# MLA query projection: interleaving the last norm statistic with the first query tiles, and an earlier start for the rotary matmuls

A Trainium2 kernel in raw Bass, reviewed for correctness before it was run.

## The reference

~~~python
import math
import jax, jax.numpy as jnp
from jax import lax
import numpy as np
D_MODEL = 1024
BATCH = 1
SEQ = 512
DEPTH = 2
DEC_BATCH = 8
DEC_SEQ = 4
PAST_LEN = 4096
PAGE_SIZE = 128
N_A_LAYERS = DEPTH // 2
N_B_LAYERS = DEPTH - N_A_LAYERS
GLA_HEADS = 4
GLA_DK = (D_MODEL // 2) // GLA_HEADS
GLA_DV = D_MODEL // GLA_HEADS
GLA_GATE_RANK = 16
GLA_GATE_TEMP = 16.0
GLA_CHUNK = 64
MLA_HEADS = 8
MLA_NOPE = 128
MLA_ROPE = 64
MLA_V = 128
MLA_Q_RANK = 384
MLA_KV_RANK = 256
ROPE_THETA = 10000.0
Q_BLOCK = 128
FFN_DIM = 2816
CONV_W = 3
EPS = 1e-6
kernel_name = 'yoco_gla_mla_convffn_step'
def rmsnorm(x, g):
    xf = x.astype(jnp.float32)
    y = xf * lax.rsqrt(jnp.mean(xf * xf, axis=-1, keepdims=True) + EPS)
    return (y * g.astype(jnp.float32)).astype(x.dtype)
def rope(x, pos):
    half = x.shape[-1] // 2
    inv = ROPE_THETA ** (-jnp.arange(half, dtype=jnp.float32) / half)
    ang = pos.astype(jnp.float32)[:, None] * inv[None, :]
    ang = ang.reshape((ang.shape[0],) + (1,) * (x.ndim - 3) + (half,))
    cos, sin = jnp.cos(ang), jnp.sin(ang)
    xf = x.astype(jnp.float32)
    x1, x2 = xf[..., :half], xf[..., half:]
    return jnp.concatenate([x1 * cos - x2 * sin, x2 * cos + x1 * sin], axis=-1).astype(x.dtype)
def gla_recurrence(q, k, v, lg, s0):
    B, T, H, _ = q.shape
    C = math.gcd(T, GLA_CHUNK)
    N = T // C
    def to_chunks(a):
        return a.reshape(B, N, C, H, a.shape[-1]).transpose(1, 0, 3, 2, 4).astype(jnp.float32)
    tril = jnp.tril(jnp.ones((C, C), dtype=bool))
    def step(S, inp):
        qc, kc, vc, gc = inp
        b = jnp.cumsum(gc, axis=2)
        b_last = b[:, :, -1:, :]
        qe = qc * jnp.exp(b)
        ke = kc * jnp.exp(-b)
        A = jnp.where(tril, jnp.einsum('bhtk,bhsk->bhts', qe, ke), 0.0)
        o = jnp.einsum('bhts,bhsv->bhtv', A, vc) + jnp.einsum('bhtk,bhkv->bhtv', qe, S)
        S_new = jnp.swapaxes(jnp.exp(b_last), -1, -2) * S + jnp.einsum(
            'bhsk,bhsv->bhkv', kc * jnp.exp(b_last - b), vc)
        return S_new, o
    S, o = lax.scan(step, s0.astype(jnp.float32), (to_chunks(q), to_chunks(k), to_chunks(v), to_chunks(lg)))
    o = o.transpose(1, 0, 3, 2, 4).reshape(B, T, H, v.shape[-1])
    return o.astype(v.dtype), S
def gla_mixer(h, s0, w_q, w_k, w_v, w_gk1, w_gk2, b_gk, w_r, g_norm, w_o):
    B, T, _ = h.shape
    q = (h @ w_q).reshape(B, T, GLA_HEADS, GLA_DK) * (GLA_DK ** -0.5)
    k = (h @ w_k).reshape(B, T, GLA_HEADS, GLA_DK)
    v = (h @ w_v).reshape(B, T, GLA_HEADS, GLA_DV)
    lg = jax.nn.log_sigmoid(((h @ w_gk1) @ w_gk2 + b_gk).astype(jnp.float32)) / GLA_GATE_TEMP
    lg = lg.reshape(B, T, GLA_HEADS, GLA_DK)
    o, s_new = gla_recurrence(q, k, v, lg, s0)
    o = rmsnorm(o, g_norm) * jax.nn.silu((h @ w_r).reshape(B, T, GLA_HEADS, GLA_DV))
    return o.reshape(B, T, GLA_HEADS * GLA_DV) @ w_o, s_new
def mla_attend(q_abs, q_rope, ckv, kr, q_pos, k_pos):
    B, T, H, R = q_abs.shape
    qb = math.gcd(T, Q_BLOCK)
    nb = T // qb
    scale = (MLA_NOPE + MLA_ROPE) ** -0.5
    def blocks(a):
        return jnp.moveaxis(a.reshape((B, nb, qb) + a.shape[2:]), 1, 0)
    def one_block(args):
        qa, qr, qp = args
        s = (jnp.einsum('bqhr,bkr->bhqk', qa, ckv) + jnp.einsum('bqhd,bkd->bhqk', qr, kr)).astype(jnp.float32) * scale
        s = jnp.where((k_pos[None, :] <= qp[:, None])[None, None], s, -jnp.inf)
        pr = jax.nn.softmax(s, axis=-1).astype(ckv.dtype)
        return jnp.einsum('bhqk,bkr->bqhr', pr, ckv)
    o = lax.map(one_block, (blocks(q_abs), blocks(q_rope), q_pos.reshape(nb, qb)))
    return jnp.moveaxis(o, 0, 1).reshape(B, T, H, R)
def mla_mixer(h, q_pos, k_pos, ckv_all, kr_all, w_dq, q_norm, w_uq, w_uk, w_uv, w_o):
    B, T, _ = h.shape
    cq = rmsnorm(h @ w_dq, q_norm)
    q = (cq @ w_uq).reshape(B, T, MLA_HEADS, MLA_NOPE + MLA_ROPE)
    q_nope = q[..., :MLA_NOPE]
    q_rope = rope(q[..., MLA_NOPE:], q_pos)
    q_abs = jnp.einsum('bthn,rhn->bthr', q_nope, w_uk)
    o_lat = mla_attend(q_abs, q_rope, ckv_all, kr_all, q_pos, k_pos)
    o = jnp.einsum('bthr,rhv->bthv', o_lat, w_uv).reshape(B, T, MLA_HEADS * MLA_V)
    return o @ w_o
def conv_ffn(h, buf, w_gate, w_up, conv_w, conv_b, w_down):
    T = h.shape[1]
    u = h @ w_gate
    upad = jnp.concatenate([buf.astype(u.dtype), u], axis=1)
    c = conv_b + sum(conv_w[j] * upad[:, j:j + T] for j in range(CONV_W))
    y = (jax.nn.gelu(c) * (h @ w_up)) @ w_down
    return y, upad[:, -(CONV_W - 1):]
def trunk(x, gla_s0, conv_s0, past_ckv, past_kr, p):
    B, T, _ = x.shape
    n_past = past_ckv.shape[1]
    q_pos = n_past + jnp.arange(T, dtype=jnp.int32)
    k_pos = jnp.arange(n_past + T, dtype=jnp.int32)
    gla_states, conv_bufs = [], []
    ckv_new = kr_new = ckv_all = kr_all = None
    for l in range(DEPTH):
        h = rmsnorm(x, p['norm_mix_pre'][l])
        if l < N_A_LAYERS:
            mix, s_new = gla_mixer(h, gla_s0[l], p['gla_w_q'][l], p['gla_w_k'][l], p['gla_w_v'][l],
                                   p['gla_w_gk1'][l], p['gla_w_gk2'][l], p['gla_b_gk'][l],
                                   p['gla_w_r'][l], p['gla_norm'][l], p['gla_w_o'][l])
            gla_states.append(s_new)
        else:
            if l == N_A_LAYERS:
                hk = rmsnorm(x, p['mla_kv_src_norm'])
                ckv_new = rmsnorm(hk @ p['mla_w_dkv'], p['mla_kv_norm'])
                kr_new = rope(hk @ p['mla_w_kr'], q_pos)
                ckv_all = jnp.concatenate([past_ckv.astype(ckv_new.dtype), ckv_new], axis=1)
                kr_all = jnp.concatenate([past_kr.astype(kr_new.dtype), kr_new], axis=1)
            j = l - N_A_LAYERS
            mix = mla_mixer(h, q_pos, k_pos, ckv_all, kr_all, p['mla_w_dq'][j], p['mla_q_norm'][j],
                            p['mla_w_uq'][j], p['mla_w_uk'], p['mla_w_uv'], p['mla_w_o'][j])
        x = x + rmsnorm(mix, p['norm_mix_post'][l])
        h = rmsnorm(x, p['norm_ffn_pre'][l])
        f, buf = conv_ffn(h, conv_s0[l], p['ffn_w_gate'][l], p['ffn_w_up'][l], p['ffn_conv_w'][l],
                          p['ffn_conv_b'][l], p['ffn_w_down'][l])
        conv_bufs.append(buf)
        x = x + rmsnorm(f, p['norm_ffn_post'][l])
    return x, jnp.stack(gla_states), jnp.stack(conv_bufs), ckv_new, kr_new
def setup_inputs(seed: int = 0) -> dict:
    key = jax.random.key(seed)
    ks = iter(jax.random.split(key, 48))
    f32 = jnp.float32
    def nrm(shape, fan_in):
        return jax.random.normal(next(ks), shape, f32) * (fan_in ** -0.5)
    def gain(shape):
        return 1.0 + 0.05 * jax.random.normal(next(ks), shape, f32)
    n_pages = PAST_LEN // PAGE_SIZE
    n_used = DEC_BATCH * n_pages
    n_pool = n_used + max(1, n_used // 4)
    D, F = D_MODEL, FFN_DIM
    out = {}
    out['x_prompt'] = jax.random.normal(next(ks), (BATCH, SEQ, D), f32)
    out['x_sample'] = jax.random.normal(next(ks), (DEC_BATCH, DEC_SEQ, D), f32)
    out['state_gla'] = 0.5 * jax.random.normal(next(ks), (N_A_LAYERS, DEC_BATCH, GLA_HEADS, GLA_DK, GLA_DV), f32)
    out['state_ffn_conv'] = jax.random.normal(next(ks), (DEPTH, DEC_BATCH, CONV_W - 1, F), f32)
    out['cache_ckv'] = jax.random.normal(next(ks), (n_pool, PAGE_SIZE, MLA_KV_RANK), f32)
    out['cache_krope'] = jax.random.normal(next(ks), (n_pool, PAGE_SIZE, MLA_ROPE), f32)
    out['page_table'] = jax.random.permutation(next(ks), n_pool)[:n_used].reshape(DEC_BATCH, n_pages).astype(jnp.int32)
    out['norm_mix_pre'] = gain((DEPTH, D))
    out['norm_mix_post'] = gain((DEPTH, D))
    out['norm_ffn_pre'] = gain((DEPTH, D))
    out['norm_ffn_post'] = gain((DEPTH, D))
    out['ffn_w_gate'] = nrm((DEPTH, D, F), D)
    out['ffn_w_up'] = nrm((DEPTH, D, F), D)
    out['ffn_conv_w'] = nrm((DEPTH, CONV_W, F), CONV_W)
    out['ffn_conv_b'] = 0.02 * jax.random.normal(next(ks), (DEPTH, F), f32)
    out['ffn_w_down'] = nrm((DEPTH, F, D), F)
    A = N_A_LAYERS
    out['gla_w_q'] = nrm((A, D, GLA_HEADS * GLA_DK), D)
    out['gla_w_k'] = nrm((A, D, GLA_HEADS * GLA_DK), D)
    out['gla_w_v'] = nrm((A, D, GLA_HEADS * GLA_DV), D)
    out['gla_w_gk1'] = nrm((A, D, GLA_GATE_RANK), D)
    out['gla_w_gk2'] = nrm((A, GLA_GATE_RANK, GLA_HEADS * GLA_DK), GLA_GATE_RANK)
    out['gla_b_gk'] = 0.1 * jax.random.normal(next(ks), (A, GLA_HEADS * GLA_DK), f32)
    out['gla_w_r'] = nrm((A, D, GLA_HEADS * GLA_DV), D)
    out['gla_norm'] = gain((A, GLA_DV))
    out['gla_w_o'] = nrm((A, GLA_HEADS * GLA_DV, D), GLA_HEADS * GLA_DV)
    Bn = N_B_LAYERS
    out['mla_kv_src_norm'] = gain((D,))
    out['mla_w_dkv'] = nrm((D, MLA_KV_RANK), D)
    out['mla_kv_norm'] = gain((MLA_KV_RANK,))
    out['mla_w_kr'] = nrm((D, MLA_ROPE), D)
    out['mla_w_uk'] = nrm((MLA_KV_RANK, MLA_HEADS, MLA_NOPE), MLA_KV_RANK)
    out['mla_w_uv'] = nrm((MLA_KV_RANK, MLA_HEADS, MLA_V), MLA_KV_RANK)
    out['mla_w_dq'] = nrm((Bn, D, MLA_Q_RANK), D)
    out['mla_q_norm'] = gain((Bn, MLA_Q_RANK))
    out['mla_w_uq'] = nrm((Bn, MLA_Q_RANK, MLA_HEADS * (MLA_NOPE + MLA_ROPE)), MLA_Q_RANK)
    out['mla_w_o'] = nrm((Bn, MLA_HEADS * MLA_V, D), MLA_HEADS * MLA_V)
    return out
def reference(x_prompt, x_sample, state_gla, state_ffn_conv, cache_ckv, cache_krope, page_table,
              norm_mix_pre, norm_mix_post, norm_ffn_pre, norm_ffn_post,
              ffn_w_gate, ffn_w_up, ffn_conv_w, ffn_conv_b, ffn_w_down,
              gla_w_q, gla_w_k, gla_w_v, gla_w_gk1, gla_w_gk2, gla_b_gk, gla_w_r, gla_norm, gla_w_o,
              mla_kv_src_norm, mla_w_dkv, mla_kv_norm, mla_w_kr, mla_w_uk, mla_w_uv,
              mla_w_dq, mla_q_norm, mla_w_uq, mla_w_o):
    p = dict(norm_mix_pre=norm_mix_pre, norm_mix_post=norm_mix_post, norm_ffn_pre=norm_ffn_pre,
             norm_ffn_post=norm_ffn_post, ffn_w_gate=ffn_w_gate, ffn_w_up=ffn_w_up, ffn_conv_w=ffn_conv_w,
             ffn_conv_b=ffn_conv_b, ffn_w_down=ffn_w_down, gla_w_q=gla_w_q, gla_w_k=gla_w_k, gla_w_v=gla_w_v,
             gla_w_gk1=gla_w_gk1, gla_w_gk2=gla_w_gk2, gla_b_gk=gla_b_gk, gla_w_r=gla_w_r, gla_norm=gla_norm,
             gla_w_o=gla_w_o, mla_kv_src_norm=mla_kv_src_norm, mla_w_dkv=mla_w_dkv, mla_kv_norm=mla_kv_norm,
             mla_w_kr=mla_w_kr, mla_w_uk=mla_w_uk, mla_w_uv=mla_w_uv, mla_w_dq=mla_w_dq, mla_q_norm=mla_q_norm,
             mla_w_uq=mla_w_uq, mla_w_o=mla_w_o)
    bp = x_prompt.shape[0]
    gla0_p = jnp.zeros((N_A_LAYERS, bp, GLA_HEADS, GLA_DK, GLA_DV), jnp.float32)
    conv0_p = jnp.zeros((DEPTH, bp, CONV_W - 1, FFN_DIM), x_prompt.dtype)
    ckv0_p = jnp.zeros((bp, 0, MLA_KV_RANK), x_prompt.dtype)
    kr0_p = jnp.zeros((bp, 0, MLA_ROPE), x_prompt.dtype)
    y_prompt, gla_p, conv_p, ckv_p, kr_p = trunk(x_prompt, gla0_p, conv0_p, ckv0_p, kr0_p, p)
    bd = x_sample.shape[0]
    past_ckv = cache_ckv[page_table].reshape(bd, -1, MLA_KV_RANK)
    past_kr = cache_krope[page_table].reshape(bd, -1, MLA_ROPE)
    y_sample, gla_s, conv_s, ckv_s, kr_s = trunk(x_sample, state_gla, state_ffn_conv, past_ckv, past_kr, p)
    return (y_prompt, y_sample, gla_p, gla_s, conv_p, conv_s, ckv_p, ckv_s, kr_p, kr_s)
_drawn_inputs = setup_inputs
def setup_inputs(seed=0):
    import zlib
    import numpy as np
    out = dict(_drawn_inputs(seed))
    spreads = {}
    factors = {'ffn_conv_b': 3.292}
    for name, (base, spread) in spreads.items():
        noise = np.random.default_rng([zlib.crc32(name.encode()), seed]).standard_normal(out[name].shape)
        drawn = base * np.exp(spread * noise) if base else spread * noise
        out[name] = __import__('jax').numpy.asarray(drawn.astype(out[name].dtype))
    for name, factor in factors.items():
        out[name] = (out[name] * factor).astype(out[name].dtype)
    return out
~~~

## The kernel before

This version passed the check below.

Parts that the change does not touch are left out, as marked.

~~~python
import numpy as np
import concourse.bass as bass
from concourse import mybir
from contextlib import ExitStack
F32 = mybir.dt.float32
F32R = mybir.dt.float32r
U32 = mybir.dt.uint32
I32 = mybir.dt.int32
ALU = mybir.AluOpType
ACT = mybir.ActivationFunctionType
AX = mybir.AxisListType
P = 128
D = 1024
DC = D // P
SEQ, NSEQ, TS = 512, 8, 4
NS = NSEQ * TS
NT = SEQ + NS
HALF = NT // 2
DEPTH = 2
H_G, DK, DV = 4, 128, 256
CH = 64
NCH = SEQ // CH
TILES = SEQ // P
RANK = 16
GATE_TEMP = 16.0
H_M, NOPE, ROPE, VD = 8, 128, 64, 128
QR, KVR = 384, 256
QC, KC = QR // P, KVR // P
FF = 2816
FC = FF // P
PAST, PAGE = 4096, 128
NPG = PAST // PAGE
ROW = KVR + ROPE
EPS = 1e-6
SCALE = (NOPE + ROPE) ** -0.5
NEG = -1e30
SLOT = FC // 2 * P
GROUP = 4 * 4 * ROW
PCOL = {}
# ... lines 40 to 45 left out
NPAR = _n
PLAIN = 4
PAIRS = FC - PLAIN
GATE_UP = 2 * PLAIN + PAIRS
DIRECT = 2
# ... lines 51 to 54 left out
PRODUCTS = 7
# ... lines 56 to 63 left out
SQ_BASE = [0, 8, 16, 24, 32, 40, 42, 45, 53, 61]
SQ_LEN = [8, 8, 8, 8, 8, 2, 3, 8, 8, 8]
# ... lines 66 to 81 left out
def trunk_program(nc, io):
    ctx = ExitStack()
    with ctx:
        def sem(name):
            return ctx.enter_context(nc.semaphore(name))
# ... lines 87 to 117 left out
        Z = A0 + 34816
        GU = 3 * CH
        GW = TILES * GU + NS
# ... lines 121 to 130 left out
        GT = Z + 80768
# ... lines 132 to 140 left out
        S = at("S", GT + 8192, [P, H_G, DV])
# ... lines 142 to 156 left out
        E = Z + 95744
        US = 2 + SEQ
        UW = US + NSEQ * (2 + TS)
        CW = UW - 2
# ... lines 161 to 228 left out
        lin = ctx.enter_context(nc.psum_tensor("lin", [P, 4, 512], F32))
        px = ctx.enter_context(nc.psum_tensor("px", [P, 4, 512], F32))
# ... lines 231 to 272 left out
        OPS = 1 + PRODUCTS + FC
        US_ALL = 3 * PLAIN + 5 * PAIRS
# ... lines 275 to 297 left out
        NU = TILES * H_G
# ... lines 299 to 304 left out
        LAG_O = 5
        UNIT_AT = {gla_slot(u): u for u in range(NU)}
        SK_AT = {14 * h + 3: h for h in range(H_G)}
        SQ_AT = {14 * h + 4: h for h in range(H_G)}
        SO_AT = {14 * h + 7: h for h in range(H_G)}
        SD_AT = {14 * h + 9 + 2 * g: (h, g) for h in range(H_G) for g in range(NSEQ // 2)}
        LAST_TURN, SAMPLE_SUM = 56, 51
        SILU_AT, GATE_AT = {54: (0, 1, 2), 55: (3, 4, 5), 57: (6,)}, {55: (0, 1), 56: (2, 3), 57: (4, 5), 58: (6,)}
        GATE_STEPS = 11
# ... lines 314 to 346 left out
        UNITS = 2 * NSEQ
# ... lines 348 to 371 left out
        BY_PAIR = (2, 4, 8)
        FIRST_ORDER = (0, 1, 2, 5, 3, 6, 7, 4)
        SECOND_ORDER = (0, 5, 1, 6, 2, 7, 3, 4)
        POOL_1ST, POOL_2ND = DC - 3, DC - 3
        LAG = 4
# ... lines 377 to 383 left out
        HALVED = (1, 3, 7, 9)
        AHEAD = {1: 4, 3: 4, 7: 4}
# ... lines 386 to 393 left out
        EARLY = 4
        LAG_D = FC // 2
        last_t = sum(AHEAD.values())
        SECOND_STEP = {0: 0, 1: 1, 5: 2, 2: 3, 6: 4, 3: 5, 7: 6, 4: 7}
# ... lines 398 to 406 left out
        def _(sp_):
# ... lines 408 to 433 left out
            load_run(io["w8"], 2, 2, 10)
            sp_.wait_ge(sq_used, SQ_LEN[0])
            sp_.dma_start(St[0][:], io["state"][0]).then_inc(st_in[0], 16)
            load_run(io["w8"], 12, 12, 2)
# ... lines 438 to 519 left out
            sp_.dma_start(io["ckv"], ckf[:]).then_inc(y_out, 16)
            sp_.wait_ge(rot_done, 3)
            sp_.dma_start(io["krope"], krf[0:ROPE, :]).then_inc(y_out, 16)
            load_run(io["w8"], P_UK, s8 + 6, 4)
# ... lines 524 to 548 left out
        def _(pool):
            g = nc.gpsimd
            def split_lo(p):
# ... lines 552 to 555 left out
                g.tensor_tensor(w_l[:, p % 2, 0:n], raw_panel(p)[:, 0:n], w_h[:, p % 2, 0:n].bitcast(F32), ALU.subtract).then_inc(w_lo, 1)
            def split_lo_at(i, step_, p, chunks):
                pool.wait_ge(w_hi, i * step_ + hi_parts(p + 1))
                n = P * chunks
# ... lines 560 to 625 left out
            for p in range(P_M1 + 2, P_M3):
                split_lo(p)
                if p == P_UK:
                    pool.wait_ge(sq_used, SQ_BASE[7])
                    pool.wait_ge(stat_ps, sums_before(7))
                    pool.wait_ge(ck_norm, KC)
                    pool.wait_ge(rot_done, 3)
                    pool.wait_ge(w_lo, lo_parts(P_UK + 1))
                    for half in range(2):
# ... lines 635 to 651 left out
        def _(act):
            fn = nc.scalar.activation
            def split_hi(p, cols=None):
# ... lines 655 to 660 left out
                fn(w_h[:, p % 2, 0:n], raw_panel(p)[:, 0:n], ACT.Copy).then_inc(w_hi, 1)
            def split_hi_at(i, step, p, chunks):
                act.wait_ge(raw_ready[p % 2], i * (8 * step) + 16 * (p // 2 + 1))
                act.wait_ge(w_used, i * step + used(p - 1))
# ... lines 665 to 668 left out
            def square(i, src):
                if i >= 2:
                    act.wait_ge(sq_used, i - 1)
                fn(sq[:, i % 2, :], src, ACT.Square).then_inc(sq_done, 1)
            def log_exp_table():
                nc.scalar.preload_act_table_set("natural_log_exp_and_others")
            def rstd(n, width, out, too=None):
                if n in BY_PAIR:
                    act.wait_ge(stat_ps, sums_before(n) + 4)
                else:
                    act.wait_ge(sq_used, SQ_BASE[n] + SQ_LEN[n])
                fn(out[:], px[:, 0:2, 0:HALF], ACT.Ln, scale=1.0 / width, bias=col("eps")).then_inc(stat_ln, 1)
                act.wait_ge(stat_ln, n + 1)
# ... lines 682 to 685 left out
            def last_squares(n, t, gain, also=None):
                i = SQ_BASE[n] + SQ_LEN[n] - 1
                act.wait_ge(sq_used, i - 1)
                act.wait_ge(h_tile, first_halves(n) + 1)
                fn(sq[:, i % 2, first], lin[:, 2 * (t % 2), 0:HALF], ACT.Square).then_inc(h_sq, 1)
# ... lines 691 to 702 left out
                fn(sq[:, i % 2, second], lin[:, 2 * (t % 2) + 1, 0:HALF], ACT.Square).then_inc(sq_done, 1)
                act.wait_ge(sq_used, i + 1)
                fn(rstd_y[:, 1, :], px[:, 1, 0:HALF], ACT.Ln, scale=1.0 / D, bias=col("eps")).then_inc(stat_ln, 1)
                act.wait_ge(stat_ln, n + 1)
                fn(rstd_p[:, 1, :], rstd_y[:, 1, :], ACT.Exp, scale=-0.5).then_inc(rstd_done, 1)
            def last_two_squares(n, t, gain):
                i = SQ_BASE[n] + SQ_LEN[n] - 1
                for m in range(2):
                    act.wait_ge(sq_used, i - 2 + m)
                    act.wait_ge(h_tile, first_halves(n) + m + 1)
                    fn(sq[:, (i - 1 + m) % 2, first], lin[:, 2 * ((t + m) % 2), 0:HALF], ACT.Square).then_inc(h_sq, 1)
# ... lines 714 to 717 left out
                for m in range(2):
# ... lines 719 to 721 left out
                    for ch in range(AHEAD[n]) if m == 0 else ():
                        act.wait_ge(h_x, ahead_before(n) + ch + 1)
                        fn(direct_x[n][:, ch, first], x[:, ch, first], ACT.Copy, scale=col(gain[0], gain[1] + ch)).then_inc(h_f, 1)
                act.wait_ge(sq_used, i + 1)
                fn(rstd_y[:, 1, :], px[:, 1, 0:HALF], ACT.Ln, scale=1.0 / D, bias=col("eps")).then_inc(stat_ln, 1)
                act.wait_ge(stat_ln, n + 1)
# ... lines 728 to 858 left out
            def ffn(layer, pa, ta, pb, tb_, n_stat):
# ... lines 860 to 1024 left out
                with act.Fori(0, DC // 2 - 1) as i:
                    for m in (1, 2):
                        for k in range(2):
                            split_hi_at(i, 4, pb + 2 * m + k + 2, 11)
                        act.wait_ge(evac, i * 2 + (tb_ + m + 1))
                        act.wait_ge(sq_used, i * 2 + (i0 + m - 1))
                        fn(sq[:, (i0 + m) % 2, :], y_ffn[:, i * 2 + m, :], ACT.Square).then_inc(sq_done, 1)
                last_squares(n_stat + 1, tb_ + DC - 1, None if layer else ("kv_src", 0), also=pb + 2 * DC)
# ... lines 1033 to 1050 left out
            for k in range(QC):
                act.wait_ge(evac, T_M1 + 4 + k)
                square(SQ_BASE[6] + k, cq[:, k, :])
                fn(cq_h[:, k, :], cq[:, k, :], ACT.Copy, scale=col("q_norm", k)).then_inc(cqh_done, 1)
            split_hi(P_UQ + 1)
            rstd(6, QR, rstd_q)
# ... lines 1057 to 1064 left out
            NM = H_M * TILES
# ... lines 1066 to 1141 left out
            output_squares(P_M3, T_M3, 7, ("ffn_pre", DC))
            next_input(2, 7, ("ffn_pre", DC), SQ_BASE[8], P_F1A)
            ffn(1, P_F1A - DIRECT, T_F1A, P_F1B, T_F1B, 8)
        @block.vector
        def _(dve):
# ... lines 1147 to 1159 left out
            def add_square(i, first, n):
                dve.wait_ge(sq_done, i + 1)
                if first:
                    if sums_before(n):
                        dve.wait_ge(stat_ps, sums_before(n))
                    v.tensor_copy(flat(ssq[:]), sq[:, i % 2, :]).then_inc(sq_used, 1)
                else:
                    dve.wait_ge(sq_used, i)
                    v.tensor_tensor(flat(ssq[:]), flat(ssq[:]), sq[:, i % 2, :], ALU.add).then_inc(sq_used, 1)
            def split_x_lo(h_, l_, ch, gain, n, tok=slice(0, NT)):
                dve.wait_ge(xh_done, n)
# ... lines 1171 to 1349 left out
            def output_tiles(t0, n, y_gain):
                for m in range(DC):
                    if m >= DC - 2:
                        half_input(n, y_mix, y_gain, (2 * (m - DC + 2),))
                        dve.wait_ge(sq_done, SQ_BASE[n] + m + 1)
                    leave(t0 + m, y_mix[:, m, :])
                    if m < DC - 2:
                        add_square(SQ_BASE[n] + m, m == 0, n)
            def next_input(event, n, t_last, y, y_gain, i0):
                dve.wait_ge(rstd_done, n + 1)
# ... lines 1360 to 1363 left out
                for ch in range(DC):
# ... lines 1365 to 1367 left out
                    if ch % 2:
                        i, m = i0 + ch, ch // 2
                        dve.wait_ge(sq_done, i + 1)
                        dve.wait_ge(stat_ps, sums_before(n + 1) + max(m - 1, 0))
                        v.tensor_tensor(pair_sum[m % 2], sq[:, (i - 1) % 2, :], sq[:, i % 2, :], ALU.add).then_inc(sq_used, 2)
            def ffn(layer, pa, ta, pb, tb_, n_stat):
                f0, us0, ps_, ts_ = layer * FC, layer * US_ALL, pa + 2 * PLAIN, ta + 2 * PLAIN
# ... lines 1375 to 1599 left out
                for k in range(FC // 2, FC):
                    operand_lo(k)
                i0 = SQ_BASE[n_stat + 1]
                def tile(i, m, squares=True):
                    dve.wait_ge(w_used, used(pb + (2 * m + 2 if m else 3)) if i is None else i * 4 + used(pb + 2 * m + 2))
# ... lines 1605 to 1610 left out
                    if i is None and m == 0:
                        dve.wait_ge(stat_ps, sums_before(n_stat + 1))
                        v.tensor_copy(flat(ssq[:]), sq[:, (i0 + m) % 2, :]).then_inc(sq_used, 1)
                    else:
                        dve.wait_ge(sq_used, i0 + m if i is None else i * 2 + (i0 + m))
                        v.tensor_tensor(flat(ssq[:]), flat(ssq[:]), sq[:, (i0 + m) % 2, :], ALU.add).then_inc(sq_used, 1)
                tile(None, 0)
                with dve.Fori(0, DC // 2 - 1) as i:
# ... lines 1619 to 1624 left out
            output_tiles(T_G2, 1, ("mix_post", 0))
            next_input(0, 1, T_F0A, y_mix, ("mix_post", 0), SQ_BASE[2])
            ffn(0, P_F0A - DIRECT, T_F0A, P_F0B, T_F0B, 2)
            next_input(1, 3, T_M1, y_ffn, ("ffn_post", 0), SQ_BASE[4])
            def rotate(n, dst):
                dve.wait_ge(rot_ps, n + 1)
                v.tensor_tensor(halves(rot[:, 0, :]), px[:, 2:4, 0:HALF], halves(sin[:]), ALU.mult).then_inc(rot_done, 1)
                v.tensor_tensor(rot[:, 1, :], dst, cos[:], ALU.mult).then_inc(rot_done, 1)
                dve.wait_ge(rot_done, 3 * n + 2)
                v.tensor_tensor(dst, rot[:, 0, :], rot[:, 1, :], ALU.add).then_inc(rot_done, 1)
            for ch in range(DC):
                if ch == 1:
# ... lines 1637 to 1645 left out
            for r in range(KC):
                if r < KC - 1:
                    add_square(SQ_BASE[5] + r, r == 0, 5)
            leave(T_M1 + 3, cq[:, 0, :], rstd_x)
            dve.wait_ge(rstd_done, 6)
# ... lines 1651 to 1658 left out
            rotate(0, krf[:])
            for k in range(QC):
                if k:
                    leave(T_M1 + 3 + k, cq[:, k, :], rstd_x)
                if k < QC - 1:
                    add_square(SQ_BASE[6] + k, k == 0, 6)
                dve.wait_ge(cqh_done, k + 1)
                v.scalar_tensor_tensor(out=cq_l[:, k, :], in0=cq[:, k, :], scalar=col("q_norm", k), in1=cq_h[:, k, :].bitcast(F32),
                                       op0=ALU.mult, op1=ALU.subtract).then_inc(cql_done, 1)
            dve.wait_ge(rstd_done, 7)
            for t in range(12):
                leave(T_UQ + t, q[:, t, :], rstd_q)
            for n in range(4):
                dve.wait_ge(evac, T_UQ + 9 + n)
                rotate(1 + n, q[:, 8 + n, :])
                for h in (2 * n, 2 * n + 1):
# ... lines 1675 to 1681 left out
            NM = H_M * TILES
# ... lines 1683 to 1702 left out
            def sample_queries():
                dve.wait_ge(w_used, used(P_M3))
                dve.wait_ge(qa_ps, 2)
                dve.wait_ge(rot_done, 15)
                for r in range(KC):
                    v.tensor_copy(qabs[:, r].rearrange("p b (h t) -> p h b t", t=TS),
# ... lines 1709 to 1803 left out
            output_tiles(T_M3, 7, ("mix_post", DC))
            next_input(2, 7, T_F1A, y_mix, ("mix_post", DC), SQ_BASE[8])
            ffn(1, P_F1A - DIRECT, T_F1A, P_F1B, T_F1B, 8)
            last_copy = lambda half: v.tensor_copy(y_ffn[:, DC - 1, (first, second)[half]], lin[:, 2 * ((T_END - 1) % 2) + half, 0:HALF])
# ... lines 1808 to 1813 left out
            for ch in range(POOL_1ST, DC):
                dve.wait_ge(h_t, last_t + ch + 1)
                add_last(ch, 0).then_inc(xv_done, 1)
            dve.wait_ge(sq_done, SQ_BASE[9] + DC)
            last_copy(1).then_inc(evac, 1)
            dve.wait_ge(rstd_done, 10)
# ... lines 1820 to 1828 left out
        def _(pe):
            mm = nc.tensor.matmul
            def take_panel(p):
                pe.wait_ge(w_lo, lo_parts(p + 1))
            def free_set(t):
                if not isinstance(t, int) or t >= 2:
                    pe.wait_ge(evac, t - 1)
            def tile_matmuls(slot, out_set, x_h, x_l, chunks, w0=0, start=True, stop=True, halves_=(0, 1)):
                n = len(chunks)
                for k, ch in enumerate(chunks):
                    for m, (w, v) in enumerate(((w_h, x_h), (w_h, x_l), (w_l, x_h))):
                        for half in halves_:
                            last = mm(lin[:, 2 * out_set + half, 0:HALF], w[:, slot, (w0 + k) * P:(w0 + k + 1) * P],
                                      (v[ch] if isinstance(v, list) else v[:, ch, :])[:, half * HALF:(half + 1) * HALF],
                                      start=start and k == 0 and m == 0, stop=stop and k == n - 1 and m == 2)
                return last
            def panel(p, t, x_h, x_l, arrive=None):
                take_panel(p)
                free_set(t)
                if arrive is not None:
                    pe.wait_ge(xl_done, arrive + DC)
                tile_matmuls(p % 2, t % 2, x_h, x_l, range(DC)).then_inc(w_used, 1)
            def last_two_tiles(p, t, n):
                i = SQ_BASE[n] + SQ_LEN[n] - 1
                part = lambda m, half, lo, hi: tile_matmuls((p + m) % 2, (t + m) % 2, xg_h, xg_l, range(lo, hi), w0=lo, start=lo == 0,
                                                            stop=hi == DC, halves_=(half,))
                take_panel(p)
                free_set(t)
                part(0, 0, 0, DC).then_inc(h_tile, 1)
                take_panel(p + 1)
                free_set(t + 1)
                part(1, 0, 0, 4)
                pe.wait_ge(sq_used, i - 1)
                pe.wait_ge(stat_ln, n)
                ones_matmuls(flat(ssq[:]), True, False).then_inc(stat_ps, 1)
# ... lines 1864 to 1872 left out
                pe.wait_ge(sq_done, i)
                mm(px[:, 1, 0:HALF], ones[:], sq[:, (i - 1) % 2, second], start=False, stop=False).then_inc(sq_used, 1)
                part(1, 1, 4, DC).then_inc(w_used, 1)
            def last_sum(n):
                i = SQ_BASE[n] + SQ_LEN[n] - 1
                pe.wait_ge(sq_done, i + 1)
                mm(px[:, 1, 0:HALF], ones[:], sq[:, i % 2, second], start=False, stop=True).then_inc(sq_used, 1)
            def last_down_tile(p, t, n, low, high):
                i = SQ_BASE[n] + SQ_LEN[n] - 1
                part = lambda slot, chunks, w0, half, start, stop: tile_matmuls(slot % 2, t % 2, a_hs, a_l, chunks, w0=w0, start=start, stop=stop, halves_=(half,))
                part(p, low, 0, 0, True, False)
                part(p, low[:EARLY], 0, 1, True, False)
                take_panel(p + 1)
                part(p + 1, high[:-1], 0, 0, False, False)
                pe.wait_ge(sq_used, i)
                pe.wait_ge(stat_ln, n)
                ones_matmuls(flat(ssq[:]), True, False).then_inc(stat_ps, 1)
# ... lines 1890 to 1900 left out
            def direct_tiles(t, n, before):
                w, x_ = direct_w[n], direct_x[n]
                pe.wait_ge(direct_in[n], 32)
                free_set(t)
                for k in range(AHEAD[n]):
                    pe.wait_ge(h_f, ahead_before(n) + k + 1)
                    direct_chunk(t, w[:, 0, :], x_, k, (0,))
                    if k == 1:
                        last_sum(n)
                free_set(t + 1)
                for k in range(AHEAD[n]):
                    direct_chunk(t + 1, w[:, 1, :], x_, k, (0,))
                for k in range(DC):
                    pe.wait_ge(xh_done, before + k + 1)
                    if k == DC - 1:
                        pair_squares(n + 1, k)
                    for m in range(DIRECT):
                        last = direct_chunk(t + m, w[:, m, :], x_, k, (1,) if k < AHEAD[n] else (0, 1))
                        if k == DC - 1:
                            last.then_inc(tile_done, 1)
                    if k % 2 and k < DC - 1:
                        pair_squares(n + 1, k)
            def first_panels(p, t, arrive, n):
                take_panel(p)
                free_set(t)
                for k in range(DC + LAG):
                    if k < DC:
                        part = dict(w0=k, start=k == 0, stop=k == DC - 1)
                        pe.wait_ge(xl_done, arrive + k + 1)
                        last = tile_matmuls(p % 2, t % 2, xg_h, xg_l, (k,), **part)
                        if k == DC - 1:
                            last.then_inc(w_used, 1)
                    if k == DC:
                        stat(n)
                    if k == LAG:
                        take_panel(p + 1)
                        free_set(t + 1)
                    if k >= LAG:
                        j = k - LAG
                        last = tile_matmuls((p + 1) % 2, (t + 1) % 2, xg_h, xg_l, (j,), w0=j, start=j == 0, stop=j == DC - 1)
                last.then_inc(w_used, 1)
            def ones_matmuls(src, start, stop):
                for half in range(2):
                    last = mm(px[:, half, 0:HALF], ones[:], src[:, half * HALF:(half + 1) * HALF], start=start, stop=stop)
                return last
            def pair_squares(n, k):
                if k == 1:
                    pe.wait_ge(stat_ln, n)
                pe.wait_ge(sq_used, SQ_BASE[n] + k + 1)
                ones_matmuls(pair_sum[k // 2 % 2], k == 1, k == SQ_LEN[n] - 1).then_inc(stat_ps, 1)
            def stat(n):
                last = SQ_BASE[n] + SQ_LEN[n] - 1
                pe.wait_ge(sq_used, last)
                if n:
                    pe.wait_ge(stat_ln, n)
                ones_matmuls(flat(ssq[:]), True, False).then_inc(stat_ps, 1)
                pe.wait_ge(sq_done, last + 1)
                ones_matmuls(sq[:, last % 2, :], False, True).then_inc(sq_used, 1)
            def values_by_token(n):
                pe.wait_ge(evac, 10 + n)
                if n == 0:
                    pe.wait_ge(gla_in, 112)
                else:
                    pe.wait_ge(vt_free, 2 * n)
                for i in range(TILES):
                    nc.tensor.transpose(px[:, 0, i * P:(i + 1) * P], vr[:, (9 + n) % 2, i * P:(i + 1) * P], ident[:])
                nc.tensor.transpose(px[:, 1, 0:P], vr[:, (9 + n) % 2, NT - P:NT], ident[:]).then_inc(vt_ps, 1)
            pe.wait_ge(cst, 32)
            for p in range(R0):
                if p == 0:
                    first_panels(0, 0, 0, 0)
                elif p > 1:
                    panel(p, p, xg_h, xg_l)
                if p in (1, 3, 5, 7):
                    h = (p - 1) // 2
                    if h == 0:
                        pe.wait_ge(evac, 1)
                        pe.wait_ge(gla_in, 112)
                    pe.wait_ge(z_free, h)
                    for half in range(2):
                        last = mm(px[:, 2 + half, 0:HALF], wgk2[:, h * DK:(h + 1) * DK],
                                  g_gk[:, half * HALF:(half + 1) * HALF], start=True, stop=True)
                    last.then_inc(z_ps, 1)
                if p >= 10:
                    values_by_token(p - 10)
            pe.wait_ge(mz, 2)
            pe.wait_ge(qkd, GATE_STEPS * H_G)
            def intra(n):
                i, h, tok = unit(n)
                c0 = i * GU
                if n:
                    pe.wait_ge(am_done, n)
                    pe.wait_ge(kdt_done, n)
                mm(k_bank_g[:, 0:CH], g_k[:, h, c0:c0 + P], g_q[:, h, c0 + CH:c0 + P], start=True, stop=True)
                mm(k_bank_g[:, CH:P], g_k[:, h, c0 + CH:c0 + GU], g_q[:, h, c0:c0 + CH], start=True, stop=True)
                nc.tensor.transpose(k_bank_g[:, P:2 * P], g_kd[:, h, tok], ident[:]).then_inc(kdt_ps, 1)
            def outputs(n):
                i, h, tok = unit(n)
                dv = slice(h * DV, (h + 1) * DV)
                pe.wait_ge(kdt_done, n + 1)
                if n:
                    pe.wait_ge(s_upd, n)
                    pe.wait_ge(on_done, n)
                mm(o_bank_g[:, DV:2 * DV], kdt[:, n % 2, :], vtok[:, i, dv], start=True, stop=True)
# ... lines 2005 to 2066 left out
            for s in range(DC * DC):
                p, c_ = R0 + s // DC, s % DC
                if c_ == 0:
                    take_panel(p)
                    free_set(p)
                if s == 1:
                    values_by_token(DC - 1)
# ... lines 2074 to 2091 left out
                if s == SAMPLE_SUM:
                    sample_sums()
                last = tile_matmuls(p % 2, p % 2, xg_h, xg_l, (c_,), w0=c_, start=c_ == 0, stop=c_ == DC - 1)
                if c_ == DC - 1:
                    last.then_inc(w_used, 1)
                elif p == P_G2 - 1:
                    last.then_inc(xg_free, 1)
            take_panel(P_G2)
            free_set(T_G2)
            for k in range(DC + LAG_O):
                if k < DC:
                    pe.wait_ge(ol_done, k + 1)
                    last = tile_matmuls(P_G2 % 2, T_G2 % 2, xg_h, xg_l, (k,), w0=k, start=k == 0, stop=k == DC - 1)
                    if k == DC - 1:
                        last.then_inc(w_used, 1)
                if k == LAG_O:
                    take_panel(P_G2 + 1)
                    free_set(T_G2 + 1)
                if k >= LAG_O:
                    j = k - LAG_O
                    last = tile_matmuls((P_G2 + 1) % 2, (T_G2 + 1) % 2, xg_h, xg_l, (j,), w0=j, start=j == 0, stop=j == DC - 1)
            last.then_inc(w_used, 1)
            for k in range(2, DC - 2):
                panel(P_G2 + k, T_G2 + k, xg_h, xg_l)
            last_two_tiles(P_F0A - 2, T_F0A - 2, 1)
            def ffn(layer, pa, ta, pb, tb_, n_stat):
                ps_, ts_, ops0, parts0, outs0 = pa + 2 * PLAIN, ta + 2 * PLAIN, layer * (PRODUCTS + FC), 4 * PAIRS * layer, 2 * PAIRS * layer
                direct_tiles(ta, n_stat - 1, 5 * DC if layer else DC)
                take_panel(pa + 2)
                free_set(ta + 2)
                for k in range(DC):
                    pe.wait_ge(xl_done, (3 if layer else 1) * DC + k + 1)
                    last = tile_matmuls((pa + 2) % 2, (ta + 2) % 2, xg_h, xg_l, (k,), w0=k, start=k == 0, stop=k == DC - 1)
                last.then_inc(w_used, 1)
                for m in range(3, 2 * PLAIN):
# ... lines 2127 to 2162 left out
                    for j in (1, 2):
                        pair(i, j)
                pair(None, PAIRS - 1)
                down = lambda k: range(k * FC // 2, (k + 1) * FC // 2)
                take_panel(pb)
                free_set(tb_)
                pe.wait_ge(u_out, outs0 + 2 * PAIRS - 1)
                for ch in range(FC // 2 + LAG_D):
                    if ch == LAG_D:
                        take_panel(pb + 1)
                        free_set(tb_ + 1)
                    if ch >= LAG_D:
                        last = tile_matmuls((pb + 1) % 2, (tb_ + 1) % 2, a_hs, a_l, (ch - LAG_D,), w0=ch - LAG_D, start=ch == LAG_D, stop=False)
                        if ch == FC // 2 + LAG_D - 1:
                            last.then_inc(w_used, 1)
                    if ch < FC // 2:
                        pe.wait_ge(op_l, ops0 + PRODUCTS + ch + 1)
                        last = tile_matmuls(pb % 2, tb_ % 2, a_hs, a_l, (ch,), w0=ch, start=ch == 0, stop=False)
                        if ch == FC // 2 - 1:
                            last.then_inc(w_used, 1)
                for m in range(2):
                    take_panel(pb + 2 + m)
                    for ch in down(1):
                        pe.wait_ge(op_l, ops0 + PRODUCTS + ch + 1)
                        last = tile_matmuls((pb + m) % 2, (tb_ + m) % 2, a_hs, a_l, (ch,), w0=ch - FC // 2, start=False, stop=ch == FC - 1)
                    last.then_inc(w_used, 1)
                def whole_tile(i, m):
                    for k in range(2):
                        pe.wait_ge(w_lo, lo_parts(pb + 2 * m + k + 1) if i is None else i * 4 + lo_parts(pb + 2 * m + k + 1))
                        if k == 0:
                            pe.wait_ge(evac, tb_ + m - 1 if i is None else i * 2 + (tb_ + m - 1))
                        tile_matmuls((pb + k) % 2, (tb_ + m) % 2, a_hs, a_l, down(k), start=k == 0, stop=k == 1).then_inc(w_used, 1)
                with pe.Fori(0, 2) as i:
                    for m in (2, 3):
                        whole_tile(i, m)
                whole_tile(None, 6)
                m = DC - 1
                take_panel(pb + 2 * m)
                free_set(tb_ + m)
                last_down_tile(pb + 2 * m, tb_ + m, n_stat + 1, down(0), down(1))
                if layer:
                    last_sum(n_stat + 1)
            ffn(0, P_F0A - DIRECT, T_F0A, P_F0B, T_F0B, 2)
            def rotate(n, src):
                if n:
                    pe.wait_ge(rot_done, 3 * n)
                for half in range(2):
                    last = mm(px[:, 2 + half, 0:HALF], swap[:], src[:, half * HALF:(half + 1) * HALF], start=True, stop=True)
                last.then_inc(rot_ps, 1)
            direct_tiles(T_M1, 3, 3 * DC)
            pe.wait_ge(raw_ready[P_M1 % 2], 16 * (P_M1 // 2 + 1))
            free_set(T_M1 + 2)
            for k in range(DC):
                last = direct_chunk(T_M1 + 2, w_raw[:, P_M1 % 2, :], xf_a, k)
            last.then_inc(w_used, 1)
            panel(P_M1 + 1, T_M1 + 3, xs_h, xs_l, arrive=16)
            stat(5)
            pe.wait_ge(mla_in, 16 * 9)
            pe.wait_ge(evac, T_M1 + 3)
            rotate(0, krf)
            panel(P_M1 + 2, T_M1 + 4, xs_h, xs_l)
            panel(P_M1 + 3, T_M1 + 5, xs_h, xs_l)
            stat(6)
            pe.wait_ge(cql_done, QC)
            for k in range(4):
                take_panel(P_UQ + k)
                for j in range(3):
                    t = T_UQ + 3 * k + j
                    free_set(t)
                    tile_matmuls((P_UQ + k) % 2, t % 2, cq_h, cq_l, range(QC), w0=j * QC).then_inc(w_used if j == 2 else tile_done, 1)
            def rotate_query(n):
                pe.wait_ge(evac, T_UQ + 9 + n)
                rotate(1 + n, q[:, 8 + n, :])
            rotate_query(0)
            pe.wait_ge(sq_used, SQ_BASE[7])
            pe.wait_ge(stat_ln, 7)
            for g in range(H_M // 4):
                for j in range(4):
                    last = mm(px[32 * j:32 * j + 32, 0, g * KVR:(g + 1) * KVR], q[:, 4 * g + j, SEQ:NT], wukt[:, 4 * g + j, :],
                              start=True, stop=True, tile_position=(0, 32 * j))
            last.then_inc(qa_ps, 1)
            pe.wait_ge(ck_norm, KC)
            for r in range(KC):
                last = nc.tensor.transpose(px[0:NS, 1, r * P:(r + 1) * P], ckf[:, r, SEQ:NT], ident[:])
            last.then_inc(ckn_ps, 1)
            pe.wait_ge(ckl_done, KC)
            for k in range(2):
                take_panel(P_UK + k)
                for j in range(4):
                    t = T_UK + 4 * k + j
                    free_set(t)
                    for r in range(KC):
                        for m, (w, v) in enumerate(((w_h, ck_h), (w_h, ck_l), (w_l, ck_h))):
                            last = mm(lin[:, 2 * (t % 2), :], w[:, (P_UK + k) % 2, (j * KC + r) * P:(j * KC + r + 1) * P], v[:, r, :],
                                      start=r == 0 and m == 0, stop=r == KC - 1 and m == 2)
                    last.then_inc(w_used if j == 3 else tile_done, 1)
                    if (k, j) == (0, 1):
                        pe.wait_ge(qa_out, 1)
                        for g in range(H_M // 4):
                            for r in range(KC):
                                last = nc.tensor.transpose(px[:, 0, r * KVR + g * P:r * KVR + (g + 1) * P],
                                                           flat(tb[:])[:, g * KVR + r * P:g * KVR + (r + 1) * P], ident[:])
                        last.then_inc(qa_ps, 1)
                    if j % 2 and 4 * k + j < 6:
                        rotate_query((4 * k + j + 1) // 2)
            for k in range(2):
                take_panel(P_UV + k)
                for j in range(4):
                    t = T_UV + 4 * k + j
                    free_set(t)
                    for r in range(KC):
                        for m, (v, w) in enumerate(((ck_h, w_h), (ck_l, w_h), (ck_h, w_l))):
                            last = mm(lin[:, 2 * (t % 2), :], v[:, r, j * P:(j + 1) * P], w[:, (P_UV + k) % 2, r * 512:(r + 1) * 512],
                                      start=r == 0 and m == 0, stop=r == KC - 1 and m == 2)
                    last.then_inc(w_used if j == 3 else tile_done, 1)
            NM = H_M * TILES
            tr_bank = (banks[3], banks[4])
            pv_bank = (banks[5], banks[6])
            pe.wait_ge(evac, T_UV)
            pe.wait_ge(rot_done, 15)
            def scores(n):
                h, qb = divmod(n, TILES)
# ... lines 2285 to 2405 left out
            page_values(UNITS - 1)
            def first_half(p, t, chunks):
                tile_matmuls(p % 2, t % 2, xg_h, xg_l, chunks, w0=chunks[0], start=chunks[0] == 0, stop=chunks[-1] == DC - 1,
                             halves_=(0,))
            nc.tensor.transpose(banks[3][0:NSEQ, 0:P], fl[:, 2, :], ident[:]).then_inc(fin_ps, 1)
            take_panel(P_M3)
            first_half(P_M3, T_M3, range(0, 3))
            pe.wait_ge(fin_v, 2)
# ... lines 2414 to 2424 left out
            last.then_inc(fin_ps, 1)
            take_panel(P_M3 + 1)
            first_half(P_M3 + 1, T_M3 + 1, range(0, 3))
            pe.wait_ge(fin_a, 2)
# ... lines 2429 to 2448 left out
            for k in range(2):
                tile_matmuls((P_M3 + k) % 2, (T_M3 + k) % 2, xg_h, xg_l, range(DC), halves_=(1,)).then_inc(w_used, 1)
            for k in range(2, DC - 2):
                panel(P_M3 + k, T_M3 + k, xg_h, xg_l)
            last_two_tiles(P_F1A - 2, T_F1A - 2, 7)
            ffn(1, P_F1A - DIRECT, T_F1A, P_F1B, T_F1B, 8)
_OUTS = [("y_t", (P, DC, NT)), ("gla_p", (P, H_G, DV)), ("gla_s", (H_G, P, NSEQ, DV)),
# ... lines 2456 to 2462 left out
def laid_out(inp):
# ... lines 2464 to 2532 left out
    out["cos"] = np.ascontiguousarray(np.tile(np.cos(ang).astype(f32).T, (4, 1)))
    out["sin"] = np.ascontiguousarray(np.tile(np.sin(ang).astype(f32).T, (4, 1)))
# ... lines 2535 to 2544 left out
def kernel(**inputs):
# ... lines 2546 to 2550 left out
    for name, arr in arrays.items():
        io[name] = nc.dram_tensor(name, arr.shape, mybir.dt.from_np(arr.dtype), kind="ExternalInput").ap()
    for name, shape in _OUTS:
        io[name] = nc.dram_tensor(name, shape, F32, kind="ExternalOutput").ap()
# ... lines 2555 to 2569 left out
~~~

## The change

The tensor engine used to sit through the whole query-norm statistic, and until all three `cq` chunks were split, before its first `P_UQ` matmul. The change splits `stat` into `stat_sum` and `stat_last` and places partial products of the first two query tiles around them. The `rotate` wait is also relaxed, so the next rotary matmul may start once the vector engine has read the previous product out of PSUM, rather than after the whole rotation.

~~~diff
--- before.py
+++ after.py
@@ -1947,16 +1947,20 @@
                 if k == 1:
                     pe.wait_ge(stat_ln, n)
                 pe.wait_ge(sq_used, SQ_BASE[n] + k + 1)
                 ones_matmuls(pair_sum[k // 2 % 2], k == 1, k == SQ_LEN[n] - 1).then_inc(stat_ps, 1)
-            def stat(n):
-                last = SQ_BASE[n] + SQ_LEN[n] - 1
-                pe.wait_ge(sq_used, last)
+            def stat_sum(n):
+                pe.wait_ge(sq_used, SQ_BASE[n] + SQ_LEN[n] - 1)
                 if n:
                     pe.wait_ge(stat_ln, n)
                 ones_matmuls(flat(ssq[:]), True, False).then_inc(stat_ps, 1)
+            def stat_last(n):
+                last = SQ_BASE[n] + SQ_LEN[n] - 1
                 pe.wait_ge(sq_done, last + 1)
                 ones_matmuls(sq[:, last % 2, :], False, True).then_inc(sq_used, 1)
+            def stat(n):
+                stat_sum(n)
+                stat_last(n)
             def values_by_token(n):
                 pe.wait_ge(evac, 10 + n)
                 if n == 0:
                     pe.wait_ge(gla_in, 112)
@@ -2204,9 +2208,9 @@
                     last_sum(n_stat + 1)
             ffn(0, P_F0A - DIRECT, T_F0A, P_F0B, T_F0B, 2)
             def rotate(n, src):
                 if n:
-                    pe.wait_ge(rot_done, 3 * n)
+                    pe.wait_ge(rot_done, 3 * n - 2)
                 for half in range(2):
                     last = mm(px[:, 2 + half, 0:HALF], swap[:], src[:, half * HALF:(half + 1) * HALF], start=True, stop=True)
                 last.then_inc(rot_ps, 1)
             direct_tiles(T_M1, 3, 3 * DC)
@@ -2221,16 +2225,31 @@
             pe.wait_ge(evac, T_M1 + 3)
             rotate(0, krf)
             panel(P_M1 + 2, T_M1 + 4, xs_h, xs_l)
             panel(P_M1 + 3, T_M1 + 5, xs_h, xs_l)
-            stat(6)
+            def query_part(k, j, chunks):
+                t = T_UQ + 3 * k + j
+                if chunks[0] == 0:
+                    free_set(t)
+                last = tile_matmuls((P_UQ + k) % 2, t % 2, cq_h, cq_l, chunks, w0=j * QC + chunks[0], start=chunks[0] == 0, stop=chunks[-1] == QC - 1)
+                if chunks[-1] == QC - 1:
+                    last.then_inc(w_used if j == 2 else tile_done, 1)
+            take_panel(P_UQ)
+            pe.wait_ge(cql_done, 1)
+            query_part(0, 0, (0,))
+            stat_sum(6)
+            pe.wait_ge(cql_done, 2)
+            query_part(0, 0, (1,))
+            stat_last(6)
+            query_part(0, 1, (0, 1))
             pe.wait_ge(cql_done, QC)
-            for k in range(4):
+            query_part(0, 0, (2,))
+            query_part(0, 1, (2,))
+            query_part(0, 2, range(QC))
+            for k in range(1, 4):
                 take_panel(P_UQ + k)
                 for j in range(3):
-                    t = T_UQ + 3 * k + j
-                    free_set(t)
-                    tile_matmuls((P_UQ + k) % 2, t % 2, cq_h, cq_l, range(QC), w0=j * QC).then_inc(w_used if j == 2 else tile_done, 1)
+                    query_part(k, j, range(QC))
             def rotate_query(n):
                 pe.wait_ge(evac, T_UQ + 9 + n)
                 rotate(1 + n, q[:, 8 + n, :])
             rotate_query(0)
~~~

## The check

The check is the build for the chip, then a run in the instruction-level simulator with its race detector on. The run must end, and the outputs must be finite and agree with the reference within bounds. The ways it can end:

A. it passes
B. a data race: two accesses to the same memory (SBUF, PSUM or DRAM) that nothing orders, a PSUM bank conflict among them
C. a semaphore race: a wait that different increments can meet, or an increment or clear that is not ordered with a wait and can change what the wait sees
D. deadlock or hang: instructions wait on each other for ever, whether the build finds the cycle, the simulator stops, or the run times out
E. NaN or inf turns up in an output or on the way
F. wrong values: finite, but they differ from the reference by more than the check allows
G. a read of memory that was never written or still holds another tile's data, or an access out of bounds
H. the build refuses the kernel: no space, an operand or instruction that the hardware rules do not allow, or a check of the builder such as low-precision accumulation
I. the chip stops the program with an error

## The review, before the run

**PSUM groups on `lin`.** Tile `T_UQ` is now accumulated in three pieces, (0), (1) and (2). Only the first has `start=True` and only the last has `stop=True`. Between them PE writes only `px[:, 0:2]` (the ones matmuls) and the other `lin` set (`T_UQ+1`). Each half is its own bank, so no `start` clears an open group. The weight index is `w0=j * QC + chunks[0]`, which gives 0, 1, 2 for j=0 and 3, 4, then 5 for j=1, as before.

**Bank reuse.** `free_set` is now load-bearing, since `cql_done >= QC` no longer comes first. `T_UQ` waits for `evac >= T_UQ-1`, so tile `T_M1+4` has left the same set. `T_UQ+1` waits for `evac >= T_UQ`, so `T_M1+5` has left. Both are right. Later pieces skip `free_set` because they continue an open group.

**Operands.** ACT writes `cq_h[:, k]` and raises `cqh_done`. DVE waits for k+1, writes `cq_l[:, k]` and raises `cql_done`. PE waits for 1, 2 and `QC` before chunks 0, 1 and 2. Safe.

**Statistic 6.** Base is 42 and length is 3.
- DVE raises `sq_used` to 43 and 44. `stat_sum` waits for 44 and `stat_ln >= 6`.
- `stat_last` waits for `sq_done >= 45` and raises `sq_used` to 45.
- `stat_ps` still gets one increment. ACT's `rstd(6)` still waits for 45.
- No wait can be met by a different increment.

**Deadlock.** PE now needs `take_panel(P_UQ)` before the statistic.
- ACT does `split_hi(P_UQ + 1)` before `rstd(6, QR, rstd_q)`, so panel `P_UQ` is split earlier still. It needs only `P_M1+2` used.
- Pool's loop reaches `P_UQ` with no extra wait; the special block is at `P_UK`.
- The DVE and ACT loops over `QC` need nothing from PE after panel `P_M1+3`. Square 44 needs `sq_used >= 43`, which DVE supplies.
- `query_part(0, 2, ...)` needs tile `T_UQ` evacuated. That needs `rstd_done >= 7`, hence `stat_last`, which PE has already issued.

No cycle.

**Increment counts.** `tile_done` still fires for j=0 and then j=1, and `w_used` for j=2, in the same order per panel. Panels k=1..3 are unchanged.

**`rotate` wait.** DVE raises `rot_done` three times per rotation, and only the first op reads `px[:, 2:4]`. For rotation n, PE waits for 3n-2 = 3(n-1)+1, which is exactly that read. The bank is free and no PE write can meet a DVE read there. The in-place writes to `krf` and `q[:, 8+n]` touch different bytes from the next source.

**Waits that leaned on the old 3n.**
- `rotate_query(0)` waits for `evac >= T_UQ+9`. Those DVE evacuations follow rotation 0, so `krf` is finished.
- `scores` and `sample_queries` wait for `rot_done >= 15` themselves.
- SP and Pool wait for 3.

**Least trusted place.** The scratch `rot` has one buffer. The old chain of DVE add, PE rotate, next DVE multiply also separated the add's read of `rot` from the next rotation's write. PE no longer supplies that link. What remains is DVE program order: a same-engine write after read, with the per-head work between (its body is not shown). The Trainium skill's VectorE page reports stale results for an unsynchronised same-engine read after write. This is the opposite case, and that page also has the next op held until the pipe empties. Write after write on `rot` is closed by `dve.wait_ge(rot_done, 3 * n + 2)`. A detector strict about same-engine write after read could object.

**Numerics and build.** Summation order within each tile is unchanged, and shapes and dtypes are as before.

A 79%, B 12%, C 2%, D 3%, E 0.5%, F 1.5%, G 1%, H 0.5%, I 0.5%
Forecast: A

## The result

The version failed with a data race.

~~~text
RaceCondition: Single-core race (core 0)
WRITE(rot_165) without proper synchronization with prior op READ(rot_165) which is DVE instruction #708, but this WRITE is only synchronized with DVE instructions through #707.
Prior Instruction I-8706 : DVE TensorTensor wait:S[rot_done]>=5 out=[dt.float32@q_146_set+4352:[[6528, 128], [1, 544]]] in=[dt.float32@rot_165_set:[[1088, 128], [1, 544]], dt.float32@rot_165_set+544:[[1088, 128], [1, 544]]] op=AluOpType.add  update:S[rot_done]++1
Current Instruction I-8713 : DVE TensorTensor wait:S[rot_ps]>=3 out=[dt.float32@rot_165_set:[[1088, 128], [1, 544]]] in=[dt.float32@px_set+1024:[[2048, 128], [512, 2], [1, 272]], dt.float32@sin_161_set:[[544, 128], [1, 544]]] op=AluOpType.mult  update:S[rot_done]++1
~~~

## The repair

A later version passed the same check. Against the failing version:

~~~diff
--- before.py
+++ after.py
@@ -1622,18 +1622,20 @@
                     half_input(3, y_ffn, ("ffn_post", 0), range(0, AHEAD[3], 2))
                     dve.wait_ge(sq_done, i0 + DC)
                     tile(None, DC - 1, squares=False)
             output_tiles(T_G2, 1, ("mix_post", 0))
             next_input(0, 1, T_F0A, y_mix, ("mix_post", 0), SQ_BASE[2])
             ffn(0, P_F0A - DIRECT, T_F0A, P_F0B, T_F0B, 2)
             next_input(1, 3, T_M1, y_ffn, ("ffn_post", 0), SQ_BASE[4])
             def rotate(n, dst):
                 dve.wait_ge(rot_ps, n + 1)
+                if n:
+                    dve.wait_ge(rot_done, 3 * n)
                 v.tensor_tensor(halves(rot[:, 0, :]), px[:, 2:4, 0:HALF], halves(sin[:]), ALU.mult).then_inc(rot_done, 1)
                 v.tensor_tensor(rot[:, 1, :], dst, cos[:], ALU.mult).then_inc(rot_done, 1)
                 dve.wait_ge(rot_done, 3 * n + 2)
                 v.tensor_tensor(dst, rot[:, 0, :], rot[:, 1, :], ALU.add).then_inc(rot_done, 1)
             for ch in range(DC):
                 if ch == 1:
                     leave(T_M1, ckf[:, 0, :])
                     leave(T_M1 + 1, ckf[:, 1, :])
                 if ch in (2, 3):
~~~

## Why

**The fault.** The change relaxed PE's wait in `rotate` from `pe.wait_ge(rot_done, 3 * n)` to `pe.wait_ge(rot_done, 3 * n - 2)`. The new number is right for PSUM: of the three DVE operations of a rotation, only the first reads `px[:, 2:4, 0:HALF]`. The old number also carried a second ordering, for the SBUF scratch `rot`, and nothing replaced it.

`rot` has one copy. In each rotation DVE writes `rot[:, 0, :]`, then `rot[:, 1, :]`, waits for `rot_done >= 3 * n + 2`, and adds the two into `dst`. The next rotation's first multiply overwrites `rot[:, 0, :]`, and the one wait ahead of it in DVE's `rotate` is for `rot_ps >= n + 1` with its own n.

**The message in numbers.**
- The prior instruction waits for `S[rot_done]>=5`, and 3n+2 = 5 gives n = 1. Its output offset 4352 is 8 × 544, which is `q[:, 8, :]`. It is rotation 1's add, and its own increment takes `rot_done` to 6.
- The current instruction waits for `S[rot_ps]>=3`, so n = 2. It is rotation 2's first multiply, reading `px` and `sin`.
- Before the change, PE's rotation 2 waited for `rot_done >= 6`. PE could raise `rot_ps` to 3 only after rotation 1's add had completed, so DVE's wait on `rot_ps` proved that the add was done.
- After the change PE waits for `rot_done >= 4`, which proves only rotation 1's first multiply. DVE's own wait for 5 proves the second multiply as well. This fits "only synchronized with DVE instructions through #707" with the add as #708. That #707 is the second multiply is inferred from this count.

**Why rotation 2 and not rotation 1.** PE's `rotate_query(0)` waits for `evac >= T_UQ+9`. DVE raises that count after rotation 0's add in code order, so that count, for which DVE also waits itself, appears to cover that add. For `rotate_query(1)` the wait is `evac >= T_UQ+10`. In DVE's code all twelve `leave(T_UQ + t, ...)` calls precede the loop that calls `rotate(1 + n, ...)`, so that count says nothing about rotation 1's add. By the same reasoning rotations 3 and 4 look exposed too, as far as the printed lines show. The tool printed only one pair.

**The repair.** The two added lines are `if n:` and `dve.wait_ge(rot_done, 3 * n)` in DVE's `rotate`, ahead of both multiplies. For n = 1 to 4 the values are 3, 6, 9 and 12, each reached when the previous rotation's add completes. One wait covers the overwrites of both halves of `rot`. It adds a real completion wait, so it cures the missing order and does not hide it. It cannot deadlock on the printed code, since DVE waits for increments of its own earlier instructions.

The repair leaves PE's `3 * n - 2` in place, so PE may still start the next rotary matmul early. It also leaves `stat_sum`, `stat_last` and `query_part` alone. The repaired version passed with these three in place, and the reported pair does not involve them. Restoring `3 * n` in PE should also remove the race at the cost of that overlap (not run).

**Not settled.** The evidence does not show whether the simulated values were wrong, nor whether the wait at n = 1 is needed.

## On a chip

Harm on a chip is not shown. The Trainium skill's VectorE page measures stale data for an unsynchronised read after write on one engine, while this is a write after a read. That page also has the next op normally start only once the pipe empties, but it notes that an op that is not held starts earlier, so safety is not proven either.

## The review in hindsight

The review found the exact place. It named `rot` as the least trusted buffer, said that the old chain of DVE add, PE rotate and next DVE multiply had been cut, and added that a strict detector could object. It then gave B only 12% and forecast A.

"What remains is DVE program order" was true of the printed lines; the step that went wrong was to take that as probably enough. It let program order and a pipe-timing remark stand in for a semaphore. The same paragraph closed write after write on `rot` by quoting a wait, but could quote none for the add's read.

The printed code gave reason to ask for one. DVE waits on its own increments in `dve.wait_ge(rot_done, 3 * n + 2)` and in `dve.wait_ge(sq_used, i)`. Those guard reads of its own results, but they show that this kernel does not treat issue order as completion.

Putting in n = 2 would have shown what the printed waits ordered: PE proves `rot_done >= 4`, DVE itself proves 5, and the add is 6. The `evac` argument, rightly used for `rotate_query(0)`, was not tried on `rotate_query(1)`, where it gives no cover.

## What to carry to other kernels

When a cross-engine wait is lowered, list every buffer the old value ordered, not only the one the wait appears to guard. Here it protected a PSUM bank and also, through the round trip, a single-copy SBUF scratch on the waiting engine's partner. This race detector did not accept program order on DVE as ordering a write after an earlier read, so look for a completion wait that covers the read. Put loop numbers into the waits for the second and third trips, because an unrelated wait may cover the first.
